# A change to a kernel

A Trainium2 kernel in Tile for eight cores. Each change is traced through the code before it is run; then its result is given, and at the end why.

## The inputs

From the reference program:

~~~python
D_MODEL = 1024
BATCH = 1
SEQ = 512
DEPTH = 1
N_META = 16
RET_HEADS = 4
RET_QK_HEAD = 128
RET_V_HEAD = 256
RET_CHUNK = 128
ROPE_BASE = 10000.0
HY_WIDTH = D_MODEL
HY_SHORT_CONV = 3
HY_EMB_DIM = 33
HY_FILTER_ORDER = 64
HY_FAST_DECAY_PCT = 0.3
HY_SLOW_DECAY_PCT = 1.5
HY_DECAY_TARGET = 1e-2
N_EXPERTS = 16
EC_CAPACITY = 2
D_FF_EXPERT = 2 * D_MODEL
RMS_EPS = 1e-6
RET_QK_W = RET_HEADS * RET_QK_HEAD
RET_V_W = RET_HEADS * RET_V_HEAD
IN_SPLITS = (RET_QK_W, RET_QK_W, RET_V_W, RET_V_W, 3 * HY_WIDTH, D_MODEL, D_MODEL)
IN_PROJ_W = sum(IN_SPLITS)
kernel_name = 'hybrid_retention_hyena_ecmoe_encoder'
~~~

The reference program's inputs, by name, type and shape, before any split over the cores:

~~~text
x: bfloat16 [1, 512, 1024]
meta_tokens: bfloat16 [16, 1024]
norm1_g: bfloat16 [1, 1024]
w_in: bfloat16 [1, 1024, 8192]
ret_decay_fwd: bfloat16 [1, 4]
ret_decay_bwd: bfloat16 [1, 4]
ret_head_norm_g: bfloat16 [1, 1024]
w_ret_out: bfloat16 [1, 1024, 1024]
hy_conv_w: bfloat16 [1, 3, 3072]
hy_conv_b: bfloat16 [1, 3072]
hy_filt_w1: bfloat16 [1, 33, 64]
hy_filt_b1: bfloat16 [1, 64]
hy_filt_w2: bfloat16 [1, 64, 64]
hy_filt_b2: bfloat16 [1, 64]
hy_filt_w3: bfloat16 [1, 64, 64]
hy_filt_b3: bfloat16 [1, 64]
hy_filt_freq: bfloat16 [1, 64]
hy_filt_w4: bfloat16 [1, 64, 2048]
hy_skip: bfloat16 [1, 1024]
w_hy_out: bfloat16 [1, 1024, 1024]
w_o: bfloat16 [1, 1024, 1024]
norm2_g: bfloat16 [1, 1024]
w_router: bfloat16 [1, 1024, 16]
w_exp_gate: bfloat16 [1, 16, 1024, 2048]
w_exp_up: bfloat16 [1, 16, 1024, 2048]
w_exp_down: bfloat16 [1, 16, 2048, 1024]
final_norm_g: bfloat16 [1024]
~~~

## The kernel

This version passes the check below. Parts that the changes do not touch are left out, as marked.

~~~python
import contextlib
import math
import ml_dtypes
import numpy as np
import concourse.bass as bass
import concourse.tile as tile
from concourse import mybir
T = 528
D = 1024
NE = 16
CAP = 66
FF = 2048
NCORE = 8
EPS = 1e-6
BF = mybir.dt.bfloat16
F16 = mybir.dt.float16
F32 = mybir.dt.float32
ALU = mybir.AluOpType
ACTF = mybir.ActivationFunctionType
AX = mybir.AxisListType
C8 = ("core_a", "core_b", "hbm")
K_D = 0
K_CA = 5
K_SA = 10
K_CAN = 15
K_TOK = 20
K_INV = 25
K_MB = 30
K_MBV = 31
K_ID = 32
K_SEL = K_ID + 128
K_FE = K_SEL + 66
K_SGN = K_FE + 66
K_WS = K_SGN + 1
K_WB = K_WS + 5
K_EPS = K_WB + 5
NCF = K_EPS + 1
NW1 = 5
NW2 = 9
MAGIC = 12582912.0
TWO_PI = 2.0 * math.pi
class Placed:
    def __init__(self, pool, order=(), base=0):
        self.pool, self.at, self.end = pool, {}, base
        for name, size in order:
            self.place(name, size)
    def place(self, key, size):
        self.at[key] = self.end
        self.end += (size + 31) // 32 * 32
    def tile(self, shape, dt, name, tag=None, bufs=1):
        key = tag or name
        size = int(np.prod(shape[1:])) * (4 if dt == F32 else 2)
        if key not in self.at:
            self.place(key, ((size + 31) // 32 * 32) * bufs)
        kw = dict(tag=tag) if tag else {}
        return self.pool.tile(list(shape), dt, name=name, bufs=bufs, offset=self.at[key], **kw)
def input_shard_spec():
    return {
        "w_hy_out": (None, None, C8),
        "w_o": (None, None, C8),
        "hy_skip": (None, C8),
        "w_router": (None, C8, None),
        "final_norm_g": (C8,),
        "w_exp_gate": (None, C8, None, None),
        "w_exp_up": (None, C8, None, None),
        "w_exp_down": (None, C8, None, None),
    }
def _tables():
    p = np.arange(128)
    t = np.arange(T, dtype=np.float64)
    tn = t / (T - 1)
    fr = np.linspace(1e-4, 15, 16)
    a2 = (2 * np.pi * t / T)[:, None] * fr[None, :]
    feat = np.concatenate([tn[:, None], np.cos(a2), -np.sin(a2)], -1).T
    cf = np.zeros((NCORE, 128, NCF), np.float32)
    for r in range(NCORE):
        for j in range(5):
            n = 128 * j + p
            th = np.pi * (2 * n + 1) / 1056
            sc = -2.0 / 1056 * (n < T)
            cf[r, :, K_CA + j] = np.cos(th / 2) * sc
            cf[r, :, K_SA + j] = np.sin(th / 2) * sc
            cf[r, :, K_CAN + j] = -np.cos(th / 2) * sc
            tok = 16 + n if j < 4 else p
            cf[r, :, K_TOK + j] = tok
            cf[r, :, K_D + j] = (r % 2) * 264.0
            if j == 4:
                cf[r, :, K_INV + j] = np.where(p < 16, 0.0, 10000.0)
        cf[r, :, K_MB] = math.log(128.0 ** -0.5)
        cf[r, :, K_MBV] = np.where(p < 16, math.log(128.0 ** -0.5), -30000.0)
        cf[r, :, K_ID:K_ID + 128] = np.eye(128)
        for i in range(50):
            cf[r, i, K_SEL + 16 + i] = 1.0
        for i in range(16):
            cf[r, (66 if r == 0 else 50) + i, K_SEL + i] = 1.0
        cf[r, :, K_SGN] = 1.0 - 2.0 * (p % 2)
        cf[r, 0:33, K_FE:K_FE + 66] = feat[:, 66 * r:66 * r + 66]
    inv = 10000.0 ** (-np.arange(64) / 64.0)
    ang = inv[:, None] * t[None, :]
    cos, sin = np.cos(ang), np.sin(ang)
    mx, mn = math.log(1e-2) / 0.3, math.log(1e-2) / 1.5
    deltas = np.abs(np.linspace(mn, mx, D))
    for r in range(NCORE):
        for j in range(5):
            n = 128 * j + p
            ok = n < T
            tt = np.where(ok, n / (T - 1), 0.0)
            cf[r, :, K_WS + j] = -tt * (deltas[1] - deltas[0])
            cf[r, :, K_WB + j] = np.where(ok, -tt * deltas[128 * r], -30000.0)
    cf[:, :, K_EPS] = EPS
    ch = np.concatenate([cos, sin], 1).astype(np.float16)
    k = np.arange(T)
    ph = np.pi * ((np.outer(2 * k + 1, 2 * k + 1)) % 4224) / 2112
    dft = (-np.cos(ph)).astype(np.float16)
    dft0 = np.ascontiguousarray(dft[:512].reshape(4, 128, T).transpose(1, 0, 2))
    dft1 = np.ascontiguousarray(dft[512:])
    return cf, ch, dft0, dft1
def kernel(tc: tile.TileContext, ins: dict, outs: list) -> None:
    nc = tc.nc
    G = [list(range(8))]
    pid = nc.partition_id()
    half = pid % 2
    head = pid // 2
    cf_np, ch_np, dft0_np, dft1_np = _tables()
    cf_d = nc.inline_tensor(cf_np, name="cfd")
    ch_d = nc.inline_tensor(ch_np, name="chd")
    dft0_d = nc.inline_tensor(dft0_np, name="dftd0")
    dft1_d = nc.inline_tensor(dft1_np, name="dftd1")
    V, S, P, TE = nc.vector, nc.scalar, nc.gpsimd, nc.tensor
    sync_dep = mybir.DependencyInfo(mybir.DependencyClass.Sync, mybir.DependencyReason.DATA)
    ET = mybir.EngineType
    with contextlib.ExitStack() as es:
# ... lines 133 to 135 left out
        def big(name="big", bufs=3):
            return ps.tile([128, 2, 512], F32, tag="big", bufs=bufs, name=name)
        def flat(t):
            return t[:].rearrange("p a b -> p (a b)")
        def small(shape=(128, 512), dt=F32, name="small"):
            return ps.tile(list(shape), dt, tag="small", bufs=2, name=name)
        def warm(n, k=512, wmat=None, pw_=None):
            if pw_ is None:
                pw_ = small(name="warm")
            if wmat is None:
                wmat = wo[:].rearrange("p c f -> p (c f)")
            for _ in range(n):
                TE.matmul(pw_[:, 0:k], wmat[:, 0:128], wmat[:, 0:k], start=True, stop=True)
        def rsqrt(out, in_):
            S.activation(out, in_, ACTF.Ln)
            S.activation(out, out, ACTF.Exp, scale=-0.5)
        LNEXP, SILU = "natural_log_exp_and_others", "silu_and_others"
        evXF = sb.tile([128, 8, 8, 66], F16, name="evXF")
# ... lines 154 to 156 left out
        evHD = sb.tile([64, 640], F16, name="evHD")
        evHDv = evHD[:, 0:T].rearrange("p (r f) -> p r f", r=8)
        evA = sb.tile([128, 8, 528], F16, name="evA")
        evAh = evA[:].rearrange("p r f -> p (r f)")[:, 0:8 * 264].rearrange("p (r f) -> p r f", r=8)
        evBH = sb.tile([128, 8, 640], F16, name="evBH")
        evB = evBH[:, :, 0:528]
        evH = evBH[:].bitcast(BF)
        evH4 = sb.tile([128, 8, 128], BF, name="evH4")
        P.memset(evH4[:], 0.0)
        evM = sb.tile([128, 8, 528], F16, name="evM")
        evP = sb.tile([128, 8, 85], F32, name="evP")
        evG = sb.tile([CAP, 8, 4], F32, name="evG")
        evY0 = sb.tile([CAP, 8, 128], BF, name="evY0")
        evY1 = sb.tile([CAP, 8, 128], BF, name="evY1")
        area = es.enter_context(tc.sbuf_pool(name="area", bufs=1))
# ... lines 172 to 176 left out
        ea = Placed(area, (
            ("hx", 2048), ("xn", 2048), ("wu1", 2048), ("wkk", 2048), ("wq", 2048),
            ("hTq", 4224), ("wu2", 2048), ("wv", 4096), ("ch", 2112), ("win", 1280), ("wu0", 2048), ("mk", 5280),
            ("v", 2560), ("PT", 2640), ("kT", 1056), ("qT", 528), ("sg", 2112), ("osq", 1056), ("rso", 1056), ("csq", 1056)))
        def allgather(ev, mine, i, pat="R p c f -> S p (R c) f"):
            cc.remote_dma_broadcast_einops(ev, mine, remote_sem=sems[i], repeat=pat,
                                           sizes=dict(p=16, q=8) if "q" in pat else None)
            cc.wait_inc(sems[i], 16, acquire=[ev])
        S.preload_act_table_set(LNEXP)
        dft = ea.tile([128, 2, 5, 640], F16, name="dft")
        S.dma_start(out=dft[:, 0, 0:2, 0:T], in_=dft0_d[:, 0:2, :])
        hx = ea.tile([82, D], BF, name="hx")
# ... lines 189 to 192 left out
        cf = sb.tile([128, NCF], F32, name="cf")
        nc.sync.dma_start(out=cf[:], in_=cf_d[bass.ds(pid, 1), :, :].rearrange("a p f -> (a p) f"))
        prm0 = ea.tile([32, 128], BF, name="prm0")
        V.memset(prm0[:], 0.0)
        prm = ea.tile([32, 128], BF, name="prm")
        V.memset(prm[:], 0.0)
        S.dma_start(out=prm0[0:8, :], in_=ins["norm1_g"][0].rearrange("(c p) -> c p", p=128))
        mlp = ea.tile([64, 192], BF, name="mlp")
        mlpb = ea.tile([64, 4], BF, name="mlpb")
        mk = ea.tile([128, 5, 264], F32, name="mk")
        mk2 = ea.tile([128, 5, 264], F32, name="mk2", tag="xn2")
        P.iota(mk[:, 0:4, :], pattern=[[-128, 4], [1, 264]], base=-16, channel_multiplier=-1, allow_small_or_imprecise_dtypes=True)
        P.iota(mk[:, 4, :], pattern=[[1, 264]], base=0, channel_multiplier=-1, allow_small_or_imprecise_dtypes=True)
        dec = ea.tile([128, 2], BF, name="dec")
        P.dma_start(out=dec[:, 0:1], in_=ins["ret_decay_fwd"][0:1, bass.ds(head, 1)].to_broadcast([128, 1]))
        P.dma_start(out=dec[:, 1:2], in_=ins["ret_decay_bwd"][0:1, bass.ds(head, 1)].to_broadcast([128, 1]))
        dcol = ea.tile([128, 128], F32, name="dcol")
        P.iota(dcol[:], pattern=[[1, 128]], base=0, channel_multiplier=0, allow_small_or_imprecise_dtypes=True)
        P.dma_start(out=mlp[0:33, 0:64], in_=ins["hy_filt_w1"][0])
        for i, n in ((0, "hy_filt_b1"), (3, "hy_filt_freq")):
# ... lines 213 to 215 left out
        def wdma(out, in_, depth=5):
            d = nc.sync.dma_start(out=out, in_=in_)
            if len(hist) >= depth:
                tc.add_manual_dep(d.ins, hist[-depth].ins.name, sync_dep, reason="pace")
            while after:
                tc.add_manual_dep(d.ins, after.pop().ins.name, sync_dep, reason="exchange first")
            hist.append(d)
        holds = {}
        after = []
        def hold(i, hh):
            if (i, hh) in holds:
                after.append(holds[i, hh])
        def wload(name, off, n):
            t = ea.tile([128, 8, n], BF, name=name)
            wdma(t[:], win_t[:, :, off])
            return t
        wu = [None] * 3
        wu[1] = wload("wu1", bass.ds(pid * 128 + 4096, 128), 128)
        wkk = wload("wkk", bass.ds(head * 128 + 512, 128), 128)
        wdma(dft[:, 0, 2:4, 0:T], dft0_d[:, 2:4, :])
        nc.sync.dma_start(out=mlp[:, 64:128], in_=ins["hy_filt_w2"][0])
        nc.sync.dma_start(out=mlp[:, 128:192], in_=ins["hy_filt_w3"][0])
        for i, n in ((1, "hy_filt_b2"), (2, "hy_filt_b3")):
            nc.sync.dma_start(out=mlpb[:, i:i + 1], in_=ins[n][0].rearrange("(p o) -> p o", o=1))
        st = ea.tile([82, 4], F32, name="st")
        xn = ea.tile([82, D], F16, name="xn")
        S.activation(xn[:, 0:560], hx[:, 0:560], ACTF.Square, accum_out=st[:, 0:1])
        V.scalar_tensor_tensor(xn[:, 560:D], hx[:, 560:D], 1.0, hx[:, 560:D], ALU.mult, ALU.mult, accum_out=st[:, 3:4])
        V.tensor_tensor(st[:, 1:2], st[:, 0:1], st[:, 3:4], ALU.add)
        S.activation(st[:, 2:3], st[:, 1:2], ACTF.Ln, scale=1.0 / D, bias=cf[0:82, K_EPS:K_EPS + 1])
        S.activation(st[:, 2:3], st[:, 2:3], ACTF.Exp, scale=-0.5)
        id16 = ea.tile([128, 128], F16, name="id16")
        V.tensor_copy(id16[:], cf[:, K_ID:K_ID + 128])
        idb = ea.tile([32, 32], BF, name="idb")
        V.tensor_copy(idb[:], cf[0:32, K_ID:K_ID + 32])
        sel = ea.tile([82, 66], F16, name="sel")
        V.tensor_copy(sel[:], cf[0:82, K_SEL:K_SEL + 66])
        win = ea.tile([128, 640], F16, name="win")
        for j in range(5):
            S.activation(win[:, 128 * j:128 * j + 128], dcol[:], ACTF.Exp, scale=cf[:, K_WS + j:K_WS + j + 1],
                         bias=cf[:, K_WB + j:K_WB + j + 1])
        pp = small([128, 1024], BF, name="pp")
        TE.transpose(pp[:, 0:32], prm0[:], idb[:])
        V.tensor_scalar(xn[:], hx[:], st[:, 2:3], None, ALU.mult)
        pf = sb.tile([128, 40], F32, name="pf")
        V.tensor_copy(pf[:, 0:8], pp[:, 0:8])
        hxT = ea.tile([128, 8, 66], F16, name="hxT")
        for hh in range(2):
            px = small(name="pxT")
            for c in range(4):
                TE.matmul(px[:, 66 * c:66 * c + 66], xn[:, 128 * (4 * hh + c):128 * (4 * hh + c) + 128], sel[:], start=True, stop=True)
            hx_op = V.tensor_tensor(hxT[:, 4 * hh:4 * hh + 4, :], px[:, 0:264].rearrange("p (c f) -> p c f", c=4),
                            pf[:, 4 * hh:4 * hh + 4].unsqueeze(2).to_broadcast([128, 4, 66]), ALU.mult)
        allgather(evXF[:], hxT[:], 0, "R p c f -> S p c R f")
        V.memset(evHD[:, T:640], 0.0)
        ones1 = sb.tile([1, 128], BF, name="ones1")
        V.memset(ones1[:], 1.0)
        ones_b = sb.tile([128, 128], BF, name="ones_b")
        V.memset(ones_b[:], 1.0 / 256)
        wg = wload("wg", bass.ds(head * 256 + 2048, 256), 256)
        tc.add_manual_dep(hist[-1].ins, hx_op.ins.name, sync_dep, reason="exchange first")
        nc.sync.dma_start(out=prm[8:17, :],
                          in_=ins["hy_conv_w"][0].rearrange("k (s f) -> (k s) f", s=3)[:, bass.ds(pid * 128, 128)])
        nc.sync.dma_start(out=prm[17:20, :], in_=ins["hy_conv_b"][0].rearrange("(s f) -> s f", s=3)[:, bass.ds(pid * 128, 128)])
        P.dma_start(out=prm[20:21, :], in_=ins["hy_skip"][:, :])
        P.dma_start(out=prm[21:22, :], in_=ins["norm2_g"][0:1, bass.ds(pid * 128, 128)])
        nc.sync.dma_start(out=prm[22:30, :], in_=ins["norm2_g"][0].rearrange("(c p) -> c p", p=128))
        retg = ea.tile([128, 2], BF, name="retg")
        P.dma_start(out=retg[:], in_=ins["ret_head_norm_g"][0, bass.ds(head * 256, 256)].rearrange("(p o) -> p o", o=2))
        w4 = ea.tile([64, 2, 128], BF, name="w4")
        wdma(w4[:], ins["hy_filt_w4"][0].rearrange("k (i f) -> k i f", i=2)[:, :, bass.ds(pid * 128, 128)])
        wq = wload("wq", bass.ds(head * 128, 128), 128)
        ch = ea.tile([128, 1056], F16, name="ch")
        wdma(ch[0:64, :], ch_d[:, :])
        wu[2] = wload("wu2", bass.ds(pid * 128 + 5120, 128), 128)
        wv = wload("wv", bass.ds(head * 256 + 1024, 256), 256)
        wu[0] = wload("wu0", bass.ds(pid * 128 + 3072, 128), 128)
        cosk, sink = ch[:, 0:T], ch[:, T:2 * T]
        P.tensor_copy(ch[64:128, 0:T], ch[0:64, 0:T])
        P.tensor_scalar(ch[64:128, T:2 * T], ch[0:64, T:2 * T], -1.0, None, ALU.mult)
        P.memset(dft[:, :, 0:4, T:640], 0.0)
        V.memset(dft[:, :, 4, :], 0.0)
        wdma(dft[0:16, 0, 4, 0:T], dft1_d[:, :])
        wro = ea.tile([128, 2, D], BF, name="wro", tag="wg")
        wdma(wro[:], ins["w_ret_out"][0, bass.ds(head * 256, 256), :].rearrange("(p s) f -> p s f", s=2))
        wga = wload("wga", bass.ds(pid * 128 + 6144, 128), 128)
        wgb = wload("wgb", bass.ds(pid * 128 + 7168, 128), 128)
        who = sb.tile([128, 8, 128], BF, name="who")
        wdma(who[:], ins["w_hy_out"][0].rearrange("(p c) f -> p c f", p=128))
        xo = sb.tile([128, 5, 128], BF, name="xo")
        V.memset(xo[:, 4, :], 0.0)
        wdma(xo[:, 0:4, :], xin.rearrange("(j p) f -> p j f", p=128)[:, :, bass.ds(pid * 128, 128)])
        P.dma_start(out=xo[0:16, 4, :], in_=ins["meta_tokens"][:, bass.ds(pid * 128, 128)])
        wo = sb.tile([128, 8, 128], BF, name="wo")
        wdma(wo[:], ins["w_o"][0].rearrange("(p c) f -> p c f", p=128))
        wrb = sb.tile([128, NE], BF, name="wrb")
        P.dma_start(out=wrb[:], in_=ins["w_router"][0])
        gfb = sb.tile([128, 128], BF, name="gfb")
        gfr = sb.tile([1, 128], BF, name="gfr")
        P.dma_start(out=gfr[:], in_=ins["final_norm_g"].rearrange("(o f) -> o f", o=1))
# ... lines 316 to 323 left out
        def wpiece(i, pool):
            e, f4, m = pieces[i]
            sh = [128, 8, 512] if m < 2 else [128, 4, 1024]
            t = area.tile(sh, BF, name="wa%d" % i, offset=8192 * pool) if isinstance(pool, int) else \
                pool.tile(sh, BF, tag="w", name="w")
# ... lines 329 to 347 left out
        lgt = ea.tile([128, 8], F32, name="lgt")
# ... lines 349 to 353 left out
        mlpf = ea.tile([64, 196], F32, name="mlpf")
# ... lines 355 to 360 left out
        def win_cols(j):
            return slice(16 + 128 * j, 144 + 128 * j) if j < 4 else slice(0, 128)
        def proj(w, wsel=slice(0, 128)):
            f = flat(big("pj"))
            for a, b in ((0, 512), (512, T)):
                for c in range(8):
                    TE.matmul(f[:, a:b], w[:, c, wsel], hT[:, c, a:b], start=(c == 0), stop=(c == 7))
            return f
        S.preload_act_table_set(SILU)
        hd = cf[0:33, K_FE:K_FE + 66]
        hd3 = ea.tile([64, 1, 66], F16, name="hd3")
        def layer(l, hd):
            kdim = 64 if l else 33
            pm = small(name="pm")
            TE.matmul(pm[0:64, 0:66], mlpf[0:kdim, 64 * l:64 * l + 64], hd, start=True, stop=True)
            va = ea.tile([64, 66], F32, tag="mlpv", name="va", bufs=2)
            vn = ea.tile([64, 66], F32, tag="mlpn", name="vn", bufs=2)
            V.tensor_scalar(va[:], pm[0:64, 0:66], mlpf[:, 192 + l:193 + l], mlpf[:, 195:196], ALU.add, ALU.mult)
            V.tensor_scalar(vn[:], va[:], 1.0 / TWO_PI, MAGIC, ALU.mult, ALU.add)
            V.tensor_scalar(vn[:], vn[:], MAGIC, -TWO_PI, ALU.subtract, ALU.mult)
            V.tensor_tensor(va[:], va[:], vn[:], ALU.add)
            V.tensor_scalar(va[:], va[:], 3.1415925, -3.1415925, ALU.min, ALU.max)
            if l == 2:
                S.activation(hd3[:, 0, :], va[:], ACTF.Sin)
                return None
            hdt = ea.tile([64, 66], F32, tag="mlph", name="hdt", bufs=2)
            S.activation(hdt[:], va[:], ACTF.Sin)
            return hdt[:]
# ... lines 389 to 392 left out
        hTq = ea.tile([128, 8, 264], F16, name="hTq")
# ... lines 394 to 396 left out
        hd2 = layer(1, hd1)
        pp2 = small([128, 1024], BF, name="pp2")
        TE.transpose(pp2[:, 0:32], prm[:], idb[:])
        V.tensor_copy(pf[:, 8:32], pp2[:, 8:32])
# ... lines 401 to 404 left out
        uct = ea.tile([128, 3, T], F16, name="uct")
        uc = [uct[:, s, :] for s in range(3)]
        def conv(s, f):
            S.activation(uc[s], f[:, 0:T], ACTF.Identity, bias=pf[:, 17 + s:18 + s], scale=pf[:, 11 + s:12 + s])
            conv_side(s, f)
        def conv_side(s, f):
            V.scalar_tensor_tensor(uc[s][:, 1:T], f[:, 0:T - 1], pf[:, 8 + s:9 + s], uc[s][:, 1:T], ALU.mult, ALU.add)
            V.scalar_tensor_tensor(uc[s][:, 0:T - 1], f[:, 1:T], pf[:, 14 + s:15 + s], uc[s][:, 0:T - 1], ALU.mult, ALU.add)
        sg = ea.tile([128, 2, 264], F32, name="sg")
        pg = big("pg")
        wg_s = wg[:].rearrange("p c (f s) -> p c s f", s=2)
        for s in range(2):
            for c in range(8):
                TE.matmul(pg[:, s, 0:264], wg_s[:, c, s, :], hTq[:, c, :], start=(c == 0), stop=(c == 7))
        S.activation(uc[1], f1[:, 0:T], ACTF.Identity, bias=pf[:, 18:19], scale=pf[:, 12:13])
        S.activation(sg[:], pg[:, :, 0:264], ACTF.Silu)
        layer(2, hd2)
        allgather(evHDv, hd3[:], 1)
        conv_side(1, f1)
        S.preload_act_table_set(LNEXP)
        csq = ea.tile([128, 2, 264], F16, name="csq")
        V.tensor_copy(csq[:, 0, :], cosk[:, bass.ds(half * 264, 264)])
        V.tensor_copy(csq[:, 1, :], sink[:, bass.ds(half * 264, 264)])
        hw = ea.tile([128, 5, 2, 128], F16, name="hw")
        hpm = ea.tile([128, 5, 2, 128], F16, name="hpm")
        def filt(j):
            pm = flat(big("pw"))
            TE.matmul(pm[:, 0:256], evHD[:, 128 * j:128 * j + 128], w4[:].rearrange("p a b -> p (a b)"), start=True, stop=True)
            V.tensor_tensor(hw[:, j, :, :], pm[:, 0:256].rearrange("p (a b) -> p a b", a=2),
                            win[:, 128 * j:128 * j + 128].unsqueeze(1).to_broadcast([128, 2, 128]), ALU.mult)
        kT = ea.tile([128, T], F16, name="kT")
        qT = ea.tile([128, 264], F16, name="qT")
        rt = ea.tile([128, 4, T], F16, name="rt", tag="xn2")
        def rotate(dst, f, n, cos_, sin_, slot):
            t1 = rt[:, slot, :]
            t2 = rt[:, slot + 1, :]
            V.tensor_tensor(t1[:, 0:n], f[:, 0:n], cos_(slice(0, 128)), ALU.mult)
            V.tensor_tensor(t2[0:64, 0:n], f[64:128, 0:n], sin_(slice(64, 128)), ALU.mult)
            V.tensor_tensor(t2[64:128, 0:n], f[0:64, 0:n], sin_(slice(0, 64)), ALU.mult)
            V.tensor_tensor(dst, t1[:, 0:n], t2[:, 0:n], ALU.add)
        fk = proj(wkk)
        pq = big("pq")
        for c in range(8):
            TE.matmul(pq[:, 0, 0:264], wq[:, c, :], hTq[:, c, :], start=(c == 0), stop=(c == 7))
        rotate(kT[:], fk, T, lambda p: cosk[p, :], lambda p: sink[p, :], 0)
        f2 = proj(wu[2])
        rotate(qT[:], flat(pq), 264, lambda p: csq[p, 0, :], lambda p: csq[p, 1, :], 2)
        conv(2, f2)
        S.activation(mk[:, 0:4, :], mk[:, 0:4, :], ACTF.Exp, bias=cf[:, K_MB:K_MB + 1])
        S.activation(mk[:, 4, :], mk[:, 4, :], ACTF.Exp, bias=cf[:, K_MBV:K_MBV + 1])
        z = ea.tile([128, 640], F16, name="z")
        P.memset(z[:, T:640], 0.0)
        V.tensor_tensor(z[:, 0:T], uc[1], uc[2], ALU.mult)
        for j in range(5):
            m = slice(0, 128) if j < 4 else slice(0, 16)
            P.tensor_scalar(dft[m, 1, j, 0:T], dft[m, 0, j, 0:T][:, ::-1],
                            cf[m, K_SGN:K_SGN + 1], None, ALU.mult)
        v = ea.tile([128, 5, 256], F16, name="v")
        for j in range(5):
            pv_ = small(name="pv_")
            for c in range(8):
                TE.matmul(pv_[:, 0:256], hT[:, c, win_cols(j)], wv[:, c, :], start=(c == 0), stop=(c == 7))
            S.copy(v[:, j, :], pv_[:, 0:256])
            filt(j)
        PT = ea.tile([128, 5, 264], F16, name="PT")
        def scores(j):
            pS = small(name="pS")
            TE.matmul(pS[:, 0:264], kT[:, win_cols(j)], qT[:], start=True, stop=True)
            V.tensor_tensor(PT[:, j, :], pS[:, 0:264], mk[:, j, :], ALU.mult)
        scores(0)
        scores(1)
        f0 = proj(wu[0])
        scores(2)
        pz = small([128, 1024], F16, name="pz")
        for j in range(5):
            TE.transpose(pz[:, 128 * j:128 * j + 128], z[:, 128 * j:128 * j + 128], id16[:])
        zT = ea.tile([128, 640], F16, name="zT")
        S.copy(zT[:], pz[:, 0:640])
        scores(3)
        scores(4)
        V.memset(hw[0:1, 0, 1, :], 0.0)
        V.tensor_tensor(hpm[:, :, 0, :], hw[:, :, 0, :], hw[:, :, 1, :], ALU.add)
        V.tensor_tensor(hpm[:, :, 1, :], hw[:, :, 0, :], hw[:, :, 1, :], ALU.subtract)
        for s in range(2):
            V.tensor_scalar(sg[:, s, :], sg[:, s, :], pf[:, 32 + s:33 + s], None, ALU.mult)
        Gs = ea.tile([128, 2, 5, 128], F16, name="Gs")
        Zs = ea.tile([128, 2, 5, 128], F16, name="Zs")
        def zspec(w):
            f = flat(big("zf"))
            for kt in range(5):
                for j in range(5):
                    TE.matmul(f[:, 128 * kt:128 * kt + 128], dft[:, w, j, 128 * kt:128 * kt + 128],
                              zT[:, 128 * j:128 * j + 128], start=(j == 0), stop=(j == 4))
            S.copy(Zs[:, w, :, :], f[:, 0:640].rearrange("p (a b) -> p a b", a=5))
# ... lines 499 to 503 left out
        osq = ea.tile([128, 2, 264], BF, name="osq")
        S.activation(osq[:], po[:, :, 0:264], ACTF.Square)
        V.tensor_tensor(sg[:], po[:, :, 0:264], sg[:], ALU.mult)
        zspec(0)
        pn = small(name="pn")
        for s in range(2):
            TE.matmul(pn[:, 0:264], ones_b[:], osq[:, s, :], start=(s == 0), stop=(s == 1))
        rso = ea.tile([128, 264], F32, name="rso")
        V.tensor_scalar(rso[:], pn[:, 0:264], EPS, None, ALU.add)
        rsqrt(rso[:], rso[:])
        At = ea.tile([128, 1, T], F16, name="At", tag="hxT")
        for s in range(2):
            V.tensor_tensor(At[:, 0, 264 * s:264 * s + 264], sg[:, s, :], rso[:], ALU.mult)
        def spectrum(kt):
            pc = small(name="pc")
            for w in range(2):
                for j in range(5):
                    TE.matmul(pc[:, 256 * w:256 * w + 256], dft[:, w, j, 128 * kt:128 * kt + 128],
                              hpm[:, j, :, :].rearrange("p a b -> p (a b)"), start=(j == 0), stop=(j == 4))
            t1 = ea.tile([128, 2, 128], F32, tag="gt", name="t1", bufs=2)
            S.activation(t1[:, 0, :], pc[:, 0:128], ACTF.Identity, scale=cf[:, K_CA + kt:K_CA + kt + 1])
            S.activation(t1[:, 1, :], pc[:, 128:256], ACTF.Identity, scale=cf[:, K_SA + kt:K_SA + kt + 1])
            V.scalar_tensor_tensor(Gs[:, 0, kt, :], pc[:, 256:384], cf[:, K_SA + kt:K_SA + kt + 1], t1[:, 0, :], ALU.mult, ALU.add)
            V.scalar_tensor_tensor(Gs[:, 1, kt, :], pc[:, 384:512], cf[:, K_CAN + kt:K_CAN + kt + 1], t1[:, 1, :], ALU.mult, ALU.add)
        Y = ea.tile([128, 2, 5, 128], F16, name="Y")
        tm = ea.tile([128, 4, 5, 128], F16, name="tm")
        zspec(1)
        Ap = ea.tile([128, 8, 264], F16, name="Ap", tag="xn2")
        def retention_out(g):
            pap = big("pap")
            for i in range(2):
                n = 2 * g + i
                for s2 in range(2):
                    TE.matmul(pap[:, i, 0:264], wro[:, s2, 128 * n:128 * n + 128], At[:, 0, 264 * s2:264 * s2 + 264],
                              start=(s2 == 0), stop=(s2 == 1))
            S.copy(Ap[:, 2 * g:2 * g + 2, :], pap[:, :, 0:264])
        for kt in range(5):
            spectrum(kt)
            if kt:
                retention_out(kt - 1)
            if kt in (2, 4):
                a, b = (0, 3) if kt == 2 else (3, 5)
                V.tensor_tensor(tm[:, 0, a:b], Zs[:, 0, a:b], Gs[:, 0, a:b], ALU.mult)
                V.tensor_tensor(tm[:, 1, a:b], Zs[:, 0, a:b], Gs[:, 1, a:b], ALU.mult)
                V.tensor_tensor(tm[:, 2, a:b], Zs[:, 1, a:b], Gs[:, 1, a:b], ALU.mult)
                V.tensor_tensor(tm[:, 3, a:b], Zs[:, 1, a:b], Gs[:, 0, a:b], ALU.mult)
                V.tensor_tensor(Y[:, 0, a:b], tm[:, 0, a:b], tm[:, 2, a:b], ALU.add)
                V.tensor_tensor(Y[:, 1, a:b], tm[:, 3, a:b], tm[:, 1, a:b], ALU.subtract)
        conv(0, f0)
        ga = sb.tile([128, 2, T], F16, name="ga")
        S.preload_act_table_set(SILU)
        f = proj(wga)
        S.activation(ga[:, 0, :], f[:, 0:T], ACTF.Tanh, scale=0.5)
        cc.remote_dma_broadcast_einops(evAh, Ap[:], remote_sem=sems[2], rearrange="R p S d -> S p R d")
        cc.wait_inc(sems[2], 16, acquire=[evAh])
        Bt = sb.tile([128, 1, T], F16, name="Bt", tag="bf")
        bt = ea.tile([128, T], F16, name="bt")
        HV = ((0, 272), (272, T))
        for i, (a, b) in enumerate(HV):
            py = big("py")
            for w in range(2):
                for kt in range(5):
                    TE.matmul(py[:, 0, 0:b - a], Y[:, w, kt, :], dft[:, w, kt, a:b], start=(w == 0 and kt == 0), stop=(w == 1 and kt == 4))
            V.scalar_tensor_tensor(bt[:, a:b], z[:, a:b], pf[:, 20:21], py[:, 0, 0:b - a], ALU.mult, ALU.add)
            holds[7, 3] = V.tensor_tensor(Bt[:, 0, a:b], bt[:, a:b], uc[0][:, a:b], ALU.mult)
            allgather(evB[:, :, a:b], Bt[:, 0, a:b], (3, 12)[i], "R (p q) f -> S (R p) q f")
        f = proj(wgb)
        S.activation(ga[:, 1, :], f[:, 0:T], ACTF.Tanh, scale=0.5)
        S.preload_act_table_set(LNEXP)
        ra = Placed(area, base=NW2 * 8192)
        la = Placed(area, base=NW2 * 8192)
        idx_b = sb.tile([128, 128], BF, name="idx_b")
        V.tensor_copy(idx_b[:], cf[:, K_ID:K_ID + 128])
        m1f = ra.tile([128, T], F32, name="m1")
        as_ = ra.tile([128, 2, T], F32, name="as_")
        hv = evAh.rearrange("p (h s) f -> p h (s f)", h=4)
        for i in range(2):
            V.tensor_tensor(as_[:, i, :], hv[:, 2 * i, :], hv[:, 2 * i + 1, :], ALU.add)
        V.tensor_tensor(as_[:, 0, :], as_[:, 0, :], as_[:, 1, :], ALU.add)
        V.scalar_tensor_tensor(m1f[:], ga[:, 0, :], 1.0, as_[:, 0, :], ALU.add, ALU.mult)
        Mt = sb.tile([128, 1, T], F16, name="Mt")
        m2 = ra.tile([128, T], F32, name="m2", tag="m2")
        for i, (a, b) in enumerate(HV):
            pb = small(name="pb")
            for c in range(8):
                TE.matmul(pb[:, 0:b - a], who[:, c, :], evB[:, c, a:b], start=(c == 0), stop=(c == 7))
            V.scalar_tensor_tensor(m2[:, a:b], ga[:, 1, a:b], 1.0, pb[:, 0:b - a], ALU.add, ALU.mult)
            holds[8, 1] = V.scalar_tensor_tensor(Mt[:, 0, a:b], m2[:, a:b], 4.0, m1f[:, a:b], ALU.mult, ALU.add)
            allgather(evM[:, :, a:b], Mt[:, 0, a:b], (4, 13)[i], "R (p q) f -> S (R p) q f")
        for i in range(NW1, 24):
            k = (i - NW1) % (NW1 + NW2)
            wpiece(i, wp if k >= NW2 else k)
        tokr = ra.tile([128, T], F32, name="tokr")
        P.iota(tokr[:, 0:512], pattern=[[1, 512]], base=16, channel_multiplier=0, allow_small_or_imprecise_dtypes=True)
        P.iota(tokr[:, 512:T], pattern=[[1, 16]], base=0, channel_multiplier=0, allow_small_or_imprecise_dtypes=True)
        i66 = ra.tile([128, CAP], F32, name="i66")
        P.iota(i66[:], pattern=[[1, CAP]], base=0, channel_multiplier=0, allow_small_or_imprecise_dtypes=True)
        tri = ra.tile([128, 128], F32, name="tri")
        V.tensor_scalar(tri[:], tokr[:, 0:128], cf[:, K_TOK:K_TOK + 1], 1e-37, ALU.is_gt, ALU.mult)
        tx = sb.tile([CAP, 512], F16, name="tx")
        V.tensor_copy(tx[:], tokr[0:CAP, 0:512])
        wr = ra.tile([128, NE], F32, name="wr")
        V.tensor_scalar(wr[:], wrb[:], pf[:, 21:22], None, ALU.mult)
        one_b = ra.tile([128, 1], BF, name="one_b")
        V.memset(one_b[:], 1.0)
        C = ra.tile([128, 2, 5, T], BF, name="C")
        P.memset(C[:, :, 4, :], 0.0)
        part = sb.tile([128, 1, 85], F32, name="part")
        P.memset(part[:], 0.0)
        tg = sb.tile([128, 5, 2, 2], F16, name="tg")
        for e in range(2):
            P.tensor_copy(tg[:, :, e, 0], cf[:, K_TOK:K_TOK + 5])
        pxo = small([128, 1024], BF, name="pxo")
        for j in range(5):
            TE.transpose(pxo[:, 128 * j:128 * j + 128], xo[:, j, :], idx_b[:])
        xoT = ra.tile([128, T], BF, name="xoT")
# ... lines 620 to 623 left out
        h2T = ra.tile([128, T], F32, name="h2T", tag="m2")
        sqT = ra.tile([128, T], BF, name="sqT", tag="sqT")
        pl = small(name="pl")
        pht = [big("pht0"), big("pht1")]
        TC = (slice(0, 128), slice(128, 256), slice(272, 400), slice(400, T), slice(256, 272))
# ... lines 629 to 645 left out
        h2 = sb.tile([128, 5, 128], F32, name="h2")
        h2b = sb.tile([128, 1, 640], BF, name="h2b")
        def h2_tile(j):
            ph = big("ph")
            for c in range(8):
                TE.matmul(ph[:, 0, 0:128], evM[:, c, win_cols(j)], wo[:, c, :], start=(c == 0), stop=(c == 7))
            V.scalar_tensor_tensor(h2[:, j, :], ph[:, 0, 0:128], 8.0, xo[:, j, :], ALU.mult, ALU.add)
# ... lines 653 to 655 left out
        rs = sb.tile([128, 5], F32, name="rs")
        V.tensor_reduce(rs[:, 0:4], evPt[:, 0:4], AX.X, ALU.add)
        V.tensor_reduce(rs[:, 4:5], evPt[:, 84:85], AX.X, ALU.add)
        S.activation(rs[:], rs[:], ACTF.Ln, scale=1.0 / D, bias=cf[:, K_EPS:K_EPS + 1])
        S.activation(rs[:], rs[:], ACTF.Exp, scale=-0.5)
        lg = ra.tile([128, 80], F32, name="lg")
        V.tensor_reduce(lg[:], evPt[:, 4:84], AX.X, ALU.add)
        h2_tile(4)
        warm(13)
        l3 = lg[:].rearrange("p (j e) -> p j e", j=5)
        sm = ra.tile([128, 3, 5], F32, name="sm")
        V.tensor_reduce(sm[:, 0, :], l3, AX.X, ALU.max)
        V.tensor_tensor(l3, l3, sm[:, 0, :].unsqueeze(2).to_broadcast([128, 5, NE]), ALU.subtract)
        V.tensor_tensor(l3, l3, rs[:].unsqueeze(2).to_broadcast([128, 5, NE]), ALU.mult)
        def norm2(j):
            S.activation(h2b[:, 0, 128 * j:128 * j + 128], h2[:, j, :], ACTF.Identity, scale=rs[:, j:j + 1])
        for j in range(3):
            norm2(j)
# ... lines 674 to 677 left out
        allgather(evH4[0:16], h2b[0:16, :, 512:640], 14)
        V.tensor_reduce(sm[:, 1, :], l3, AX.X, ALU.add)
        V.reciprocal(sm[:, 2, :], sm[:, 1, :])
        ao = sb.tile([128, 2, 5], F32, name="ao")
        V.tensor_tensor(ao[:], l3[:, :, bass.ds(pid * 2, 2)].rearrange("p j e -> p e j"),
                        sm[:, 2, :].unsqueeze(1).to_broadcast([128, 2, 5]), ALU.mult)
        abc = ra.tile([128, 2, T], F32, name="abc")
        P01 = sb.tile([128, 2, 5, CAP], BF, name="P01")
        rk = ra.tile([128, 2, 5], F32, name="rk")
        for e in range(2):
            pabf = flat(big("pab"))
            for j in (4, 0, 1, 2, 3):
                o, n = (256 + 128 * j, 128) if j < 4 else (240, 16)
                TE.matmul(pabf[:, o:o + n], ao[:, e, j:j + 1].to_broadcast([128, 128]),
                          cf[:, K_ID:K_ID + n], start=True, stop=True)
            if e == 0:
                V.tensor_copy(abc[:, e, 0:272], pabf[:, 240:512])
            else:
                S.copy(abc[:, e, 0:272], pabf[:, 240:512])
            S.copy(abc[:, e, 272:T], pabf[:, 512:768])
        S.preload_act_table_set(SILU)
        warm(5)
        def compare(e):
            for j in (4, 0, 1, 2, 3):
                m, a, b = (slice(0, 128), 16 + 128 * j, 144 + 128 * j) if j < 4 else (slice(0, 16), 0, 16)
                if a:
                    V.tensor_scalar(C[m, e, j, 0:a], abc[m, e, 0:a], ao[m, e, j:j + 1], None, ALU.is_lt)
                V.scalar_tensor_tensor(C[m, e, j, a:b], abc[m, e, a:b], ao[m, e, j:j + 1], tri[m, 0:b - a],
                                       ALU.subtract, ALU.is_lt)
                if b < T:
                    V.tensor_scalar(C[m, e, j, b:T], abc[m, e, b:T], ao[m, e, j:j + 1], None, ALU.is_le)
        def rank(e, nwarm=0):
            pr = small(name="pr")
            for jj, j in enumerate((4, 0, 1, 2, 3)):
                for i in range(5):
                    TE.matmul(pr[:, i:i + 1], C[:, e, j, win_cols(i)], one_b[:], start=(jj == 0 and i == 0),
                              stop=(jj == 4 and i == 4))
                if nwarm:
                    warm(nwarm)
            V.tensor_tensor(rk[:, e, :], pr[:, 0:5], cf[:, K_INV:K_INV + 5], ALU.add)
            V.tensor_tensor(P01[:, e], i66[:].unsqueeze(1).to_broadcast([128, 5, CAP]),
                            rk[:, e, :].unsqueeze(2).to_broadcast([128, 5, CAP]), ALU.is_equal)
        xe = sb.tile([128, 2, 8, CAP], BF, name="xe")
        def gather(e):
            for hh in range(2):
                px = small(name="px")
                for c in range(4):
                    for j in range(5):
                        TE.matmul(px[:, CAP * c:CAP * c + CAP], (evH[:, 4 * hh + c, 128 * j:128 * j + 128] if j < 4 else evH4[:, 4 * hh + c, :]), P01[:, e, j, :],
                                  start=(j == 0), stop=(j == 4))
                V.tensor_tensor(xe[:, e, 4 * hh:4 * hh + 4, :], px[:, 0:264].rearrange("p (c f) -> p c f", c=4),
                                pf[:, 22 + 4 * hh:26 + 4 * hh].unsqueeze(2).to_broadcast([128, 4, CAP]), ALU.mult)
# ... lines 730 to 733 left out
        idg = sb.tile([CAP, 1, 4], F32, name="idg")
        def index():
            pi = small(name="pi")
            V.tensor_copy(tg[:, :, :, 1].rearrange("p j e -> p e j"), ao[:])
            for e in range(2):
                for j in range(5):
                    TE.matmul(pi[0:CAP, 2 * e:2 * e + 2], P01[:, e, j, :], tg[:, j, e, :], start=(j == 0), stop=(j == 4))
            V.tensor_copy(idg[:, 0, :], pi[0:CAP, 0:4])
            allgather(evG[:], idg[:], 7)
# ... lines 743 to 745 left out
        def gate_up(e, f4):
            hid = hids[e]
            pgu = big("pgu")
            for m in range(2):
                w = wgu[e, f4, m]
                for f in range(4):
                    for c in range(8):
                        TE.matmul(pgu[:, m, CAP * f:CAP * f + CAP], w[:, c, 128 * f:128 * f + 128], xe[:, e, c, :],
                                  start=(c == 0), stop=(c == 7))
            sl = sls[f4 % 2]
            S.activation(sl, pgu[:, 0, 0:264], ACTF.Silu)
            V.tensor_tensor(hid[:, 4 * f4:4 * f4 + 4, :].rearrange("p a b -> p (a b)"), sl, pgu[:, 1, 0:264], ALU.mult)
# ... lines 758 to 764 left out
        PgT = la.tile([CAP, 16, 512], BF, name="PgT")
        def onehot(i):
            r, e = divmod(i, 2)
            V.tensor_scalar(PgT[:, i, :], tx[:], evG[:, r, 2 * e:2 * e + 1], evG[:, r, 2 * e + 1:2 * e + 2],
                            ALU.is_equal, ALU.mult)
        h3 = la.tile([128, 4, 128], F32, name="h3")
        def combine(e, ev, pacc, j):
            for r in range(8):
                TE.matmul(pacc, PgT[:, 2 * r + e, 128 * j:128 * j + 128], ev[:, r, :], start=(e == 0 and r == 0), stop=(r == 7))
        for e in range(2):
# ... lines 775 to 780 left out
            ye = la.tile([CAP, 8, 128], BF, name="ye%d" % e)
            if e == 0:
# ... lines 783 to 792 left out
                yT = la.tile([128, 8, CAP], BF, name="yT")
                V.tensor_copy(yT[:, 0:4, :].rearrange("p a b -> p (a b)"), pye[:, 0, 0:264])
                S.copy(yT[:, 4:8, :].rearrange("p a b -> p (a b)"), pye[:, 1, 0:264])
                gate_up(1, 0)
                ptr = small([128, 1024], BF, name="ptr")
                for n in range(8):
                    TE.transpose(ptr[0:CAP, 128 * n:128 * n + 128], yT[:, n, :], idx_b[:])
                V.tensor_copy(ye[:].rearrange("p a b -> p (a b)"), ptr[0:CAP, :])
                for i in range(16):
                    onehot(i)
            else:
                pye = big("pye")
                for f4 in range(3):
                    for f in range(4):
                        for n in range(8):
                            TE.matmul(pye[:, n // 4, CAP * (n % 4):CAP * (n % 4) + CAP], wdn[e, f4][:, f, 128 * n:128 * n + 128],
                                      hid[:, 4 * f4 + f, :], start=(f4 == 0 and f == 0 and n % 4 == 0), stop=(f4 == 2 and f == 3 and n % 4 == 3))
                        if f4 == 2:
                            warm(1)
                    if f4 == 0:
                        for j in range(4):
                            pacc = small(name="pacc")
                            combine(0, evY0, pacc[:, 0:128], j)
                            V.tensor_tensor(h3[:, j, :], pacc[:, 0:128], h2[:, j, :], ALU.add)
                yT = la.tile([128, 8, CAP], BF, name="yT1")
                V.tensor_copy(yT[:, 0:4, :].rearrange("p a b -> p (a b)"), pye[:, 0, 0:264])
                S.copy(yT[:, 4:8, :].rearrange("p a b -> p (a b)"), pye[:, 1, 0:264])
                pyn = [big("pyn0"), big("pyn1")]
                outs_ = ((pyn[0][0:CAP, 0, :], 0, 512), (pyn[1][0:CAP, 0, 0:256], 512, 768), (pyn[1][0:CAP, 1, 0:256], 768, 1024))
                for f in range(4):
                    for o, a, b in outs_:
                        TE.matmul(o, hid[:, 12 + f, :], wdn[e, 3][:, f, a:b], start=(f == 0), stop=(f == 3))
                    if f == 1:
                        for n in range(8):
                            o, a, b = outs_[0 if n < 4 else 1 if n < 6 else 2]
                            TE.matmul(o[:, 128 * n - a:128 * n + 128 - a], yT[:, n, :], idx_b[:], start=False, stop=False)
                yf = ye[:].rearrange("p a b -> p (a b)")
                S.copy(yf[:, 0:512], outs_[0][0])
                V.tensor_copy(yf[:, 512:768], outs_[1][0])
                S.copy(yf[:, 768:1024], outs_[2][0])
            ev = (evY0, evY1)[e]
            cc.remote_dma_broadcast_einops(ev[:], ye[:], remote_sem=sems[8 + e], rearrange="R p S d -> S p R d")
            cc.wait_inc(sems[8 + e], 16, acquire=[ev[:]])
        pacc = []
        for j in range(4):
            pacc.append((small(name="pacc")[:, 0:128] if j % 2 == 0 else big("pacc")[:, 0, 0:128]))
            TE.matmul(pacc[j], cf[:, K_ID:K_ID + 128], h3[:, j, :], start=True, stop=False)
        warm(4, pw_=big("warm")[:, 0, :])
        fin = sb.tile([128, 4, 130], BF, name="fin", tag="bf")
        junk4 = la.tile([128, 128], F32, name="junk4")
        fs = la.tile([128, 4, 4], F32, name="fs")
# ... lines 844 to 860 left out
~~~

## The check

Each version is built for the chip and then run in the instruction-level simulator with its race detector on. The run must end, and the outputs must be finite and agree with the reference within bounds. A version can fail by a data race, a semaphore race, a deadlock, NaN or inf, wrong values, a read of memory that it has not written, or a refusal by the build. The simulator fills memory that was never written with NaN and refuses most reads of bytes that still belong to an earlier tile. Tile gives a tile its slot at its first write; tiles of one tag take their slots in the order in which the code first writes them, while other ready work may be reordered; a deadlock over slots is found when the kernel is built.

## Change 1, to the kernel above

~~~diff
--- before.py
+++ after.py
@@ -34,7 +34,8 @@
 K_WS = K_SGN + 1
 K_WB = K_WS + 5
 K_EPS = K_WB + 5
-NCF = K_EPS + 1
+K_ODD = K_EPS + 1
+NCF = K_ODD + 2
 NW1 = 5
 NW2 = 9
 MAGIC = 12582912.0
@@ -86,6 +87,8 @@
             cf[r, :, K_D + j] = (r % 2) * 264.0
             if j == 4:
                 cf[r, :, K_INV + j] = np.where(p < 16, 0.0, 10000.0)
+        for i in range(2):
+            cf[r, :, K_ODD + i] = 2 * (128 * (2 + i) + p) + 1
         cf[r, :, K_MB] = math.log(128.0 ** -0.5)
         cf[r, :, K_MBV] = np.where(p < 16, math.log(128.0 ** -0.5), -30000.0)
         cf[r, :, K_ID:K_ID + 128] = np.eye(128)
@@ -112,7 +115,7 @@
     k = np.arange(T)
     ph = np.pi * ((np.outer(2 * k + 1, 2 * k + 1)) % 4224) / 2112
     dft = (-np.cos(ph)).astype(np.float16)
-    dft0 = np.ascontiguousarray(dft[:512].reshape(4, 128, T).transpose(1, 0, 2))
+    dft0 = np.ascontiguousarray(dft[:256].reshape(2, 128, T).transpose(1, 0, 2))
     dft1 = np.ascontiguousarray(dft[512:])
     return cf, ch, dft0, dft1
 def kernel(tc: tile.TileContext, ins: dict, outs: list) -> None:
@@ -232,7 +235,6 @@
         wu = [None] * 3
         wu[1] = wload("wu1", bass.ds(pid * 128 + 4096, 128), 128)
         wkk = wload("wkk", bass.ds(head * 128 + 512, 128), 128)
-        wdma(dft[:, 0, 2:4, 0:T], dft0_d[:, 2:4, :])
         nc.sync.dma_start(out=mlp[:, 64:128], in_=ins["hy_filt_w2"][0])
         nc.sync.dma_start(out=mlp[:, 128:192], in_=ins["hy_filt_w3"][0])
         for i, n in ((1, "hy_filt_b2"), (2, "hy_filt_b3")):
@@ -266,6 +268,9 @@
                 TE.matmul(px[:, 66 * c:66 * c + 66], xn[:, 128 * (4 * hh + c):128 * (4 * hh + c) + 128], sel[:], start=True, stop=True)
             hx_op = V.tensor_tensor(hxT[:, 4 * hh:4 * hh + 4, :], px[:, 0:264].rearrange("p (c f) -> p c f", c=4),
                             pf[:, 4 * hh:4 * hh + 4].unsqueeze(2).to_broadcast([128, 4, 66]), ALU.mult)
+        ang_ = ea.tile([128, 1280], F32, name="ang_", tag="tm")
+        ang = ang_[:, 0:2 * T].rearrange("p (a b) -> p a b", a=2)
+        P.iota(ang, pattern=[[0, 2], [2, T]], base=1, channel_multiplier=0, allow_small_or_imprecise_dtypes=True)
         allgather(evXF[:], hxT[:], 0, "R p c f -> S p c R f")
         V.memset(evHD[:, T:640], 0.0)
         ones1 = sb.tile([1, 128], BF, name="ones1")
@@ -282,6 +287,11 @@
         nc.sync.dma_start(out=prm[22:30, :], in_=ins["norm2_g"][0].rearrange("(c p) -> c p", p=128))
         retg = ea.tile([128, 2], BF, name="retg")
         P.dma_start(out=retg[:], in_=ins["ret_head_norm_g"][0, bass.ds(head * 256, 256)].rearrange("(p o) -> p o", o=2))
+        turn = dft[:, 1, 0:4, :].rearrange("p a b -> p (a b)").bitcast(F32)[:, 0:2 * T].rearrange("p (a b) -> p a b", a=2)
+        for i in range(2):
+            P.tensor_scalar(ang[:, i, :], ang[:, i, :], cf[:, K_ODD + i:K_ODD + i + 1], -1056.0, ALU.mult, ALU.add)
+            P.tensor_scalar(turn[:, i, :], ang[:, i, :], 1.0 / 4224, MAGIC, ALU.mult, ALU.add)
+            P.tensor_scalar(turn[:, i, :], turn[:, i, :], -MAGIC, -4224.0, ALU.add, ALU.mult)
         w4 = ea.tile([64, 2, 128], BF, name="w4")
         wdma(w4[:], ins["hy_filt_w4"][0].rearrange("k (i f) -> k i f", i=2)[:, :, bass.ds(pid * 128, 128)])
         wq = wload("wq", bass.ds(head * 128, 128), 128)
@@ -292,8 +302,8 @@
         wu[0] = wload("wu0", bass.ds(pid * 128 + 3072, 128), 128)
         cosk, sink = ch[:, 0:T], ch[:, T:2 * T]
         P.tensor_copy(ch[64:128, 0:T], ch[0:64, 0:T])
-        P.tensor_scalar(ch[64:128, T:2 * T], ch[0:64, T:2 * T], -1.0, None, ALU.mult)
-        P.memset(dft[:, :, 0:4, T:640], 0.0)
+        P.tensor_scalar(ch[64:128, T:2 * T], ch[0:64, T:2 * T], -1.0, 0.0, ALU.mult, ALU.add)
+        P.memset(dft[:, 0, 0:4, T:640], 0.0)
         V.memset(dft[:, :, 4, :], 0.0)
         wdma(dft[0:16, 0, 4, 0:T], dft1_d[:, :])
         wro = ea.tile([128, 2, D], BF, name="wro", tag="wg")
@@ -418,6 +428,8 @@
                 TE.matmul(pg[:, s, 0:264], wg_s[:, c, s, :], hTq[:, c, :], start=(c == 0), stop=(c == 7))
         S.activation(uc[1], f1[:, 0:T], ACTF.Identity, bias=pf[:, 18:19], scale=pf[:, 12:13])
         S.activation(sg[:], pg[:, :, 0:264], ACTF.Silu)
+        V.tensor_tensor(ang, ang, turn, ALU.add)
+        S.activation(dft[:, 0, 2:4, 0:T], ang, ACTF.Sin, scale=TWO_PI / 4224 * (1.0 - 1e-7))
         layer(2, hd2)
         allgather(evHDv, hd3[:], 1)
         conv_side(1, f1)
@@ -454,11 +466,12 @@
         S.activation(mk[:, 4, :], mk[:, 4, :], ACTF.Exp, bias=cf[:, K_MBV:K_MBV + 1])
         z = ea.tile([128, 640], F16, name="z")
         P.memset(z[:, T:640], 0.0)
+        P.memset(dft[:, 1, 0:4, T:640], 0.0)
         V.tensor_tensor(z[:, 0:T], uc[1], uc[2], ALU.mult)
         for j in range(5):
             m = slice(0, 128) if j < 4 else slice(0, 16)
             P.tensor_scalar(dft[m, 1, j, 0:T], dft[m, 0, j, 0:T][:, ::-1],
-                            cf[m, K_SGN:K_SGN + 1], None, ALU.mult)
+                            cf[m, K_SGN:K_SGN + 1], 0.0, ALU.mult, ALU.add)
         v = ea.tile([128, 5, 256], F16, name="v")
         for j in range(5):
             pv_ = small(name="pv_")
@@ -526,7 +539,7 @@
             V.scalar_tensor_tensor(Gs[:, 0, kt, :], pc[:, 256:384], cf[:, K_SA + kt:K_SA + kt + 1], t1[:, 0, :], ALU.mult, ALU.add)
             V.scalar_tensor_tensor(Gs[:, 1, kt, :], pc[:, 384:512], cf[:, K_CAN + kt:K_CAN + kt + 1], t1[:, 1, :], ALU.mult, ALU.add)
         Y = ea.tile([128, 2, 5, 128], F16, name="Y")
-        tm = ea.tile([128, 4, 5, 128], F16, name="tm")
+        tm = ea.tile([128, 4, 5, 128], F16, name="tm", tag="tm")
         zspec(1)
         Ap = ea.tile([128, 8, 264], F16, name="Ap", tag="xn2")
         def retention_out(g):
@@ -588,7 +601,7 @@
             for c in range(8):
                 TE.matmul(pb[:, 0:b - a], who[:, c, :], evB[:, c, a:b], start=(c == 0), stop=(c == 7))
             V.scalar_tensor_tensor(m2[:, a:b], ga[:, 1, a:b], 1.0, pb[:, 0:b - a], ALU.add, ALU.mult)
-            holds[8, 1] = V.scalar_tensor_tensor(Mt[:, 0, a:b], m2[:, a:b], 4.0, m1f[:, a:b], ALU.mult, ALU.add)
+            holds[8, 2] = V.scalar_tensor_tensor(Mt[:, 0, a:b], m2[:, a:b], 4.0, m1f[:, a:b], ALU.mult, ALU.add)
             allgather(evM[:, :, a:b], Mt[:, 0, a:b], (4, 13)[i], "R (p q) f -> S (R p) q f")
         for i in range(NW1, 24):
             k = (i - NW1) % (NW1 + NW2)
@@ -685,16 +698,16 @@
         P01 = sb.tile([128, 2, 5, CAP], BF, name="P01")
         rk = ra.tile([128, 2, 5], F32, name="rk")
         for e in range(2):
-            pabf = flat(big("pab"))
+            pab = [small(name="pab0"), big("pab1")[:, 0, :]]
             for j in (4, 0, 1, 2, 3):
-                o, n = (256 + 128 * j, 128) if j < 4 else (240, 16)
-                TE.matmul(pabf[:, o:o + n], ao[:, e, j:j + 1].to_broadcast([128, 128]),
+                i, o, n = (j // 2, 16 * (j < 2) + 128 * (j % 2), 128) if j < 4 else (0, 0, 16)
+                TE.matmul(pab[i][:, o:o + n], ao[:, e, j:j + 1].to_broadcast([128, 128]),
                           cf[:, K_ID:K_ID + n], start=True, stop=True)
             if e == 0:
-                V.tensor_copy(abc[:, e, 0:272], pabf[:, 240:512])
+                V.tensor_copy(abc[:, e, 0:272], pab[0][:, 0:272])
             else:
-                S.copy(abc[:, e, 0:272], pabf[:, 240:512])
-            S.copy(abc[:, e, 272:T], pabf[:, 512:768])
+                S.copy(abc[:, e, 0:272], pab[0][:, 0:272])
+            S.copy(abc[:, e, 272:T], pab[1][:, 0:256])
         S.preload_act_table_set(SILU)
         warm(5)
         def compare(e):
@@ -817,8 +830,8 @@
                 yT = la.tile([128, 8, CAP], BF, name="yT1")
                 V.tensor_copy(yT[:, 0:4, :].rearrange("p a b -> p (a b)"), pye[:, 0, 0:264])
                 S.copy(yT[:, 4:8, :].rearrange("p a b -> p (a b)"), pye[:, 1, 0:264])
-                pyn = [big("pyn0"), big("pyn1")]
-                outs_ = ((pyn[0][0:CAP, 0, :], 0, 512), (pyn[1][0:CAP, 0, 0:256], 512, 768), (pyn[1][0:CAP, 1, 0:256], 768, 1024))
+                outs_ = ((big("pyn0")[0:CAP, 0, :], 0, 512), (big("pyn1")[0:CAP, 0, 0:256], 512, 768),
+                         (small(name="pyn2")[0:CAP, 0:256], 768, 1024))
                 for f in range(4):
                     for o, a, b in outs_:
                         TE.matmul(o, hid[:, 12 + f, :], wdn[e, 3][:, f, a:b], start=(f == 0), stop=(f == 3))
~~~

### Trace

1. Hunks in order.
   - Constants and `_tables`: `K_ODD`, `NCF` 304 to 306, two new columns in `cf`.
   - `dft0` shrinks to [128, 2, 528]; the `wdma` of `dft[:, 0, 2:4]` is removed.
   - `ang_` (F32, 5120 bytes, tag "tm") is written by `P.iota`.
   - `turn` is an F32 view of `dft[:, 1, 0:4, :]`, with six `P.tensor_scalar`.
   - The `ch` sign flip and the `dft` mirror gain `0.0, ALU.add`; the pad memset splits in two.
   - A V add and an S `Sin` fill `dft[:, 0, 2:4, 0:T]`; `tm` takes tag "tm".
   - `holds[8, 1]` becomes `holds[8, 2]`.
   - `pab` becomes one `small` and one `big`; `pyn`'s third part moves to `small`.

2. Table. `K_EPS` = 303, so `K_ODD` = 304 and 305, inside `NCF` = 306. Column i holds 2(128(2+i)+p)+1, the odd factor of row n = 256+128i+p. The inner `i` loops do not clash. `cf` grows from 1216 to 1224 bytes, at most 32 with padding. The remaining load `dft0_d[:, 0:2, :]` reads both rows of the new table in bounds.

3. Does the formula give -cos? `iota` with `[[0, 2], [2, T]]`, base 1 gives 2k+1: 1 for k = 0, 529 for k = 264, 1055 for k = 527. Times the odd factor, minus 1056: x = ab - 1056. The largest ab is 1023*1055 = 1079265, below 2^24, so it is exact. sin(2π(ab-1056)/4224) = -cos(2πab/4224), and the old table has π·ab/2112, the same angle.

4. Range. `1.0 / 4224, MAGIC` rounds x/4224 (at most about 255) to an integer; `-MAGIC`, `-4224.0` gives minus the multiple. x is odd, so x is at least 1 from a half-turn at 2112, a margin of 1/4224 = 2.4e-4 against fp32 error of about 3e-5. The sum lies within ±2111, and times 2π/4224 that is 3.1401, below π. Values are finite and agree to fp16 rounding.

5. View. `dft[:, 1, 0:4, :]` is 2560 contiguous F16 per partition, 5120 bytes; as F32 it is 1280, of which 1056 are used. It starts 6400 bytes into the tile, a multiple of 4, as the Trainium skill's SBUF page requires of operand starts. `ang` and `turn` are both [128, 2, 528]. Does anything else touch these bytes before the V add? `P.memset(dft[:, 0, 0:4, T:640])` is now row 0 only, and `V.memset(dft[:, :, 4, :])` is at j = 4. Nothing does.

6. Are scratch bits left in `dft[:, 1]`? After the add, `P.memset(dft[:, 1, 0:4, T:640], 0.0)` covers columns 528 to 639 for j = 0..3, and the mirror loop writes 0:528 on all 128 partitions for j = 0..3 and on 16 for j = 4, whose other partitions are zeroed by V. Every byte that `zspec(1)` and `spectrum` read is rewritten. The V read before the P overwrite is a WAR on the same tile, which Tile orders with a semaphore.

7. Readers of `dft[:, 0, 2:4]`. The mirror for j = 2, 3 and the matmuls come later in code than the `Sin`, and pad columns 528:640 come from the memset. `Sin` stands before `layer(2, hd2)`, itself a `Sin`, and before `preload_act_table_set(LNEXP)`, so no new table set is needed.

8. GpSimd. The Trainium skill warns that consecutive Pool instructions are not a barrier between cores that read each other's partitions. Here every P instruction reads and writes the same partitions, and `cf` rows match them. The `ch[64:128]` flip reads DMA-written rows 0:64, as before. No operand is PSUM. A pointer scalar with an immediate is an ordinary `tensor_scalar` form, and adding 0.0 changes at most the sign of a zero. The V add has two SBUF inputs starting at partition 0, so no quadrant mismatch.

9. Tag "tm". `ang_` is 1280*4 = 5120 and `tm` 4*5*128*2 = 5120, one slot. `tm` is first written at kt == 2, after the `Sin` has read `ang_`; no cycle. The offset is now taken earlier, and keys placed between the two shift by 5120 bytes; `ea`'s sum is unchanged. `ra`, `la` and the weight pieces overlap `ea` by address, but the printed accesses to those `ea` tiles precede the overlapping writes in code, so the waits point backwards.

10. Pacing. One `wdma` fewer shifts `hist[-depth]` by one, always to an earlier DMA; `hist[-1]` at `hx_op` is still `wg`. `holds[8, 2]` moves an ordering edge to a later key; `hold`'s callers and part of `wpiece` are left out. If the key is not met, only the edge is lost. If it is met, the Mt operation precedes the piece loads in code. A cycle is not visible.

11. `pab`. j = 4 writes small 0:16, j = 0 16:144, j = 1 144:272; j = 2 and 3 write big 0:128 and 128:256. Copies take 0:272 and 0:256, as the old 240:512 and 512:768. All are single start/stop groups on disjoint columns, so a later start, which clears bits and not data, loses nothing. For e = 0 V and S read different banks.

12. Slots. PSUM is 3 bigs of two banks plus 2 smalls, eight banks. `pab0` for e = 0 and 1 takes the two smalls in turn; `warm(5)` follows after the first copy. No printed small stays open there.

13. `pyn2`. The smalls before it are the four `pacc` read into `h3` and the warms, all finished by earlier instructions. Its group has its own bank: start at f = 0, identity adds for n = 6, 7 at columns 0:128 and 128:256 after f = 1, stop at f = 3. The final `pacc` j = 0 takes the other small; j = 2 waits for `S.copy(yf[:, 768:1024])`, which needs only earlier matmuls. Bigs `pyn0`, `pyn1` fit with `pye`, and all are read before the later bigs need them.

14. Weighing. No fault followed. The riskiest access is the F32 scratch in `dft[:, 1]`; it is closed by the later memset and the mirror loop, ordered as WAR after the V add. Residual doubt lies in the left-out `hold` calls and the few bytes added to `cf`. The forecast is a pass.

Verdict before the run: it passes the check (chance of passing: 83 in 100).

### Result

The version passed the check.

## Why change 1 passed

A near version deadlocked:

~~~text
concourse.bass_interp.DeadlockException: Deadlock detected!
Tile wg_211 (needed by I-212, InstDMACopy from kernel.py::220) is waiting for a slot of tag 'offset=68768 bytes=4096 bufs=1 align_bytes=32' of pool 'area' (bufs=1); live tiles on the bytes of that tag's free slots: ang_202.
If tiles on the same bytes must be live at the same time, give one of them other bytes, for example with offset= or a larger ring window.
Core 0, ins I-213, InstDMACopy from kernel.py::281 deadlocked waiting for instruction I-212, InstDMACopy from kernel.py::220 to start in instruction I-213
[cut]
~~~

From that version to this one:

~~~diff
--- before.py
+++ after.py
@@ -269,6 +269,7 @@
             hx_op = V.tensor_tensor(hxT[:, 4 * hh:4 * hh + 4, :], px[:, 0:264].rearrange("p (c f) -> p c f", c=4),
                             pf[:, 4 * hh:4 * hh + 4].unsqueeze(2).to_broadcast([128, 4, 66]), ALU.mult)
-        ang = ea.tile([128, 2, T], F32, name="ang", tag="tm")
-        P.iota(ang[:], pattern=[[0, 2], [2, T]], base=1, channel_multiplier=0, allow_small_or_imprecise_dtypes=True)
+        ang_ = ea.tile([128, 1280], F32, name="ang_", tag="tm")
+        ang = ang_[:, 0:2 * T].rearrange("p (a b) -> p a b", a=2)
+        P.iota(ang, pattern=[[0, 2], [2, T]], base=1, channel_multiplier=0, allow_small_or_imprecise_dtypes=True)
         allgather(evXF[:], hxT[:], 0, "R p c f -> S p c R f")
         V.memset(evHD[:, T:640], 0.0)
@@ -303,5 +304,5 @@
         P.tensor_copy(ch[64:128, 0:T], ch[0:64, 0:T])
         P.tensor_scalar(ch[64:128, T:2 * T], ch[0:64, T:2 * T], -1.0, 0.0, ALU.mult, ALU.add)
-        P.memset(dft[:, :, 0:4, T:640], 0.0)
+        P.memset(dft[:, 0, 0:4, T:640], 0.0)
         V.memset(dft[:, :, 4, :], 0.0)
         wdma(dft[0:16, 0, 4, 0:T], dft1_d[:, :])
@@ -428,6 +429,6 @@
         S.activation(uc[1], f1[:, 0:T], ACTF.Identity, bias=pf[:, 18:19], scale=pf[:, 12:13])
         S.activation(sg[:], pg[:, :, 0:264], ACTF.Silu)
-        V.tensor_tensor(ang[:], ang[:], turn, ALU.add)
-        S.activation(dft[:, 0, 2:4, 0:T], ang[:], ACTF.Sin, scale=TWO_PI / 4224 * (1.0 - 1e-7))
+        V.tensor_tensor(ang, ang, turn, ALU.add)
+        S.activation(dft[:, 0, 2:4, 0:T], ang, ACTF.Sin, scale=TWO_PI / 4224 * (1.0 - 1e-7))
         layer(2, hd2)
         allgather(evHDv, hd3[:], 1)
@@ -466,4 +467,5 @@
         z = ea.tile([128, 640], F16, name="z")
         P.memset(z[:, T:640], 0.0)
+        P.memset(dft[:, 1, 0:4, T:640], 0.0)
         V.tensor_tensor(z[:, 0:T], uc[1], uc[2], ALU.mult)
         for j in range(5):
~~~

The easiest place to break is the shared tag "tm". `Placed.tile` calls `self.place(key, ...)` only when `key not in self.at`, so the first tile of a tag fixes the bytes reserved. Tile supplies the other half: a tag's slot is as large as its largest tile.

Here `ang_` is 1280 F32, 5120 bytes, equal to `tm` at 4*5*128*2 = 5120, so `wg`, the next key placed, begins past the slot. In the near version `ang` was [128, 2, T] F32, 4224 bytes. `wg` was therefore placed 4224 bytes into the 5120-byte slot, over its last 896 bytes, and the message names `ang_202` live on the bytes that `wg_211` wants.

`ang` is released only after its `Sin`. In code order that stands on the Scalar queue behind `S.activation(sg[:], pg...)`, which needs the `wg` matmuls, so in that order the wait can never end. The message prints the slot wait; the rest of the cycle is read from the order of the code.

A second risk is closed too. The near `P.memset(dft[:, :, 0:4, T:640], 0.0)` came after `turn` was written and would have zeroed parts of it. Restricting it to index 0, and clearing index 1 after the V add, protects `turn`. What that alone would have done is not run.

On a chip. No chip run of this version is shown, and a pass in the simulator leaves that open.

The trace in hindsight. The forecast was right. Step 9 decided it with 5120 against 5120, though without saying that the first placement fixes the reservation; steps 5 and 6 closed the risk to `turn`.

Step 8 is false in "every P instruction reads and writes the same partitions": the `ch` flip reads 0:64 and writes 64:128. Step 10 is false in "always to an earlier DMA": from `wv` on, `hist[-5]` is unchanged (`wg` for `wv`).

Step 10 on `holds` rested on left-out callers, and step 9 on partly unseen weight pieces; the pass settles both for this build, as it does the added `cf` bytes.

To carry over. When a scratch tile joins the tag of a later, larger tile under an allocator that reserves bytes at the first call, check that the first tile is as large as the largest, and find which key is placed next.
